# A change to a kernel

A Trainium2 kernel in raw Bass. Each change is traced through the code before it is run; then its result is given, and at the end why.

## The inputs

From the reference program:

~~~python
D_MODEL = 1024
BATCH = 1
SEQ = 512
DEPTH = 2
A_HEADS = 4
A_HEAD_DIM = 256
A_WIDTH = A_HEADS * A_HEAD_DIM
A_CHUNK = 64
CONV_WIDTH = 4
B_GROUPS = 4
B_GROUP_DIM = 256
B_WIDTH = B_GROUPS * B_GROUP_DIM
POOL_WINDOWS = (2, 4, 8, 16)
C_HEADS = 16
C_HEAD_DIM = 64
C_WIDTH = C_HEADS * C_HEAD_DIM
KV_RANK = 256
IDX_HEADS = 4
IDX_DIM = 64
TOP_K_MAX = 256
Q_BLOCK = 128
NUM_BUCKETS = 32
MAX_DISTANCE = 128
EPS = 1e-6
N_EVEN = (DEPTH + 1) // 2
N_ODD = DEPTH // 2
EVEN_SPLITS = (A_WIDTH, A_WIDTH, A_WIDTH, A_WIDTH, A_WIDTH, 2 * A_HEADS, B_WIDTH, B_WIDTH)
EVEN_IN = sum(EVEN_SPLITS)
ODD_SPLITS = (C_WIDTH, KV_RANK, IDX_HEADS * IDX_DIM, IDX_DIM, IDX_HEADS, C_WIDTH)
ODD_IN = sum(ODD_SPLITS)
N_MIXERS = 2
N_HEADS = 16
HEAD_DIM = 64
ATTN_WIDTH = N_HEADS * HEAD_DIM
A_KV_HEADS = 2
A_WINDOW = 128
B_KV_HEADS = 2
CMP_BLOCK = 32
CMP_STRIDE = 16
CMP_HIDDEN = 256
SEL_BLOCK = 64
SEL_TOPK = 16
SEL_LOCAL = 2
B_WINDOW = 512
REL_BUCKETS = 32
REL_MAX_DIST = 1024
def setup_inputs(seed=0):
    out = dict(first_inputs(seed))
    for name, value in second_inputs(seed + 1).items():
        if name != "x":
            out[name + "_2"] = value
    return out
def setup_inputs(seed=0):
    import zlib
    import numpy as np
    out = dict(_drawn_inputs(seed))
    spreads = {}
    factors = {'e_g_head': 5.278,
     'e_s_pool': 6.232,
     'o_norm': 4.941,
     'o_g_kv': 8.0,
     'o_g_q': 8.0,
     'o_g_k': 8.0,
     'attn_norm_2': 6.037,
     'a_b_qkv_2': 24.584,
     'a_sinks_2': 64.0,
     'a_b_o_2': 22.432,
     'b_cmp_pos_2': 200.0,
     'rel_table_2': 4.307,
     'ffn_norm_2': 8.0,
     'ffn_w_gu_2': 3.24,
     'ffn_w_down_2': 3.22,
     'b_w_in_2': 8.0,
     'b_cmp_w1_2': 8.0,
     'b_cmp_w2_2': 8.0,
     'b_w_o_2': 8.0}
    for name, (base, spread) in spreads.items():
        noise = np.random.default_rng([zlib.crc32(name.encode()), seed]).standard_normal(out[name].shape)
        drawn = base * np.exp(spread * noise) if base else spread * noise
        out[name] = jnp.asarray(drawn.astype(out[name].dtype))
    for name, factor in factors.items():
        out[name] = (out[name] * factor).astype(out[name].dtype)
    return out
~~~

## The kernel

This version passes the check below. Parts that the changes do not touch are left out, as marked.

~~~python
import math
from contextlib import ExitStack
import numpy as np
import concourse.bass as bass
from concourse import mybir
F32 = mybir.dt.float32
F32R = mybir.dt.float32r
ALU = mybir.AluOpType
ACT = mybir.ActivationFunctionType
AX_X = mybir.AxisListType.X
P = 128
SEQ = 512
DM = 1024
MT = DM // P
# ... lines 15 to 21 left out
NH = 16
# ... lines 23 to 35 left out
        self.sem = sem
# ... lines 37 to 44 left out
        self.wait, self.done = wait, done
# ... lines 46 to 49 left out
class Kernel:
    def __init__(self, nc, dram, ctx):
# ... lines 52 to 54 left out
        self.banks = ctx.enter_context(nc.psum_tensor("banks", [P, 8, 512], F32))
        self.ps = [self.banks[:, i, :] for i in range(8)]
        self.plan = self.weight_plan()
# ... lines 58 to 67 left out
    def load(self, pairs):
        nc, arrived = self.nc, self.sig("small_loads")
        with self.block() as block:
            @block.sync
            def _(sp):
                for dst, src in pairs:
                    sp.dma_start(dst, src, allow_slow_non_contiguous=True).then_inc(arrived.sem, 16)
                sp.wait_ge(arrived.sem, arrived.at(16 * len(pairs)))
        arrived.advance(16 * len(pairs))
    def start_load(self, name, pairs):
        nc, arrived = self.nc, self.sig(name)
        with self.block() as block:
            @block.sync
            def _(sp):
                for dst, src in pairs:
                    sp.dma_start(dst, src, allow_slow_non_contiguous=True).then_inc(arrived.sem, 16)
# ... lines 84 to 89 left out
    def turn(self, tiles, src, dst):
        nc, turned, kept = self.nc, self.sig("tile_turned"), self.sig("tile_kept")
        with self.block() as block:
            @block.tensor
            def _(pe):
                for m in range(tiles):
# ... lines 96 to 100 left out
            def _(dve):
                for m in range(tiles):
                    dve.wait_ge(turned.sem, turned.at(m + 1))
                    nc.vector.tensor_copy(dst(m), self.ps[m % 2][:, :].rearrange("p (t c) -> p t c", t=4)).then_inc(kept.sem, 1)
        turned.advance(tiles)
        kept.advance(tiles)
    def norm(self, c, tiles, src, gain, out, hi=None, lo=None, squares=None, loads=None, wait_loads=False):
# ... lines 108 to 111 left out
        parts = tiles if squares is None else 1
# ... lines 113 to 117 left out
        def on_sp(sp):
            if loads is not None:
                for dst, load in loads[1]:
                    sp.dma_start(dst, load, allow_slow_non_contiguous=True).then_inc(arrived.sem, 16)
        def on_act(act):
            if squares is None:
                for m in range(tiles):
# ... lines 125 to 128 left out
            if hi is not None:
                for m in range(tiles):
                    act.wait_ge(scaled.sem, scaled.at(m + 1))
                    nc.scalar.activation(hi(m), out(m), ACT.Copy).then_inc(high.sem, 1)
# ... lines 133 to 141 left out
        def on_dve(dve):
            dve.wait_ge(summed.sem, summed.at(parts))
            nc.vector.tensor_scalar(rs[:, 0, :], self.ps[2][:, :], 1.0 / (tiles * P), EPS, ALU.mult,
# ... lines 145 to 148 left out
            for m in range(tiles):
# ... lines 150 to 157 left out
            if hi is not None:
                dve.wait_ge(high.sem, high.at(tiles))
                nc.vector.tensor_tensor(lo(tiles - 1), out(tiles - 1), hi(tiles - 1).bitcast(F32),
# ... lines 161 to 163 left out
        def done():
            if squares is None:
                squared.advance(tiles)
# ... lines 167 to 169 left out
            scaled.advance(tiles)
            if hi is not None:
                high.advance(tiles)
                low.advance(tiles)
# ... lines 174 to 185 left out
    def norm_heads(self, x, heads, width, member, spread, gain):
# ... lines 187 to 189 left out
        with ExitStack() as ctx:
            sq = self.xtmp
            rs = self.sb(ctx, f"hrs{self.stage_n}", [heads, 2, 512])
            self.stage_n += 1
            block = ctx.enter_context(self.block())
            @block.scalar
            def _(act):
                for m in range(MT):
                    act.wait_ge(summed.sem, summed.at(m - 1))
                    nc.scalar.activation(sq[:, m % 2, :], x[:, m, :], ACT.Square).then_inc(squared.sem, 1)
                act.wait_ge(root.sem, root.at(1))
                nc.scalar.activation(rs[:, 0, :], rs[:, 0, :], ACT.Sqrt).then_inc(root.sem, 1)
            @block.tensor
            def _(pe):
                for m in range(MT):
                    pe.wait_ge(squared.sem, squared.at(m + 1))
                    nc.tensor.matmul(self.ps[0][0:heads, :], member[:, m, :], sq[:, m % 2, :], start=(m == 0),
                                     stop=(m == MT - 1)).then_inc(summed.sem, 1)
                pe.wait_ge(root.sem, root.at(3))
                for m in range(MT):
                    pe.wait_ge(scaled.sem, scaled.at(m - 1))
                    nc.tensor.matmul(self.ps[1 + m % 2][:, :], spread[:, m, :], rs[:, 1, :], start=True,
                                     stop=True).then_inc(out.sem, 1)
            @block.vector
            def _(dve):
                dve.wait_ge(summed.sem, summed.at(MT))
                nc.vector.tensor_scalar(rs[:, 0, :], self.ps[0][0:heads, :], 1.0 / width, EPS, ALU.mult,
                                        ALU.add).then_inc(root.sem, 1)
                dve.wait_ge(root.sem, root.at(2))
                nc.vector.reciprocal(rs[:, 1, :], rs[:, 0, :]).then_inc(root.sem, 1)
                for m in range(MT):
                    dve.wait_ge(out.sem, out.at(m + 1))
                    nc.vector.scalar_tensor_tensor(x[:, m, :], x[:, m, :], gain(m), self.ps[1 + m % 2][:, :], ALU.mult,
                                                   ALU.mult).then_inc(scaled.sem, 1)
# ... lines 224 to 230 stand in the diff
        self.planned += 1
        after_this = self.plan[self.planned] if self.planned < len(self.plan) else None
        _, kc, cpt, pairs, weights, rolled = spec
        U = 2 * cpt
        L = [len(steps[0]), len(steps[1])]
        LB = L[0] + L[1]
        raw, whi, wlo = self.raw, self.whi, self.wlo
        landed = [self.sig("weights_landed0"), self.sig("weights_landed1")]
        high, low = self.sig("weights_high"), self.sig("weights_low")
        summed, evac = self.sig("tile_summed"), self.sig("tile_steps")
        pieces = len(weights(0, 0, 0))
        def done_steps(i, j, k):
            return evac.at(i * LB + (L[0] if j else 0) + k)
        def wait_chunk(i, j, half):
            return i * U + j * cpt + half
        def loop(eng, n, body, first=0):
            if rolled and n > first + 1:
                with eng.Fori(first, n) as i:
                    body(i)
            else:
                for i in range(first, n):
                    body(i)
        with ExitStack() as ctx:
            stage = prepare(ctx) if prepare is not None else None
            block = ctx.enter_context(self.block())
            @block.sync
            def _(sp):
                if stage is not None:
                    stage.on_sp(sp)
                def load(i, q):
# ... lines 261 to 273 left out
            def split_chunk(eng, who, slot, k_tiles, weights_here, slot_free, nth):
                a = raw[:, slot, 0:k_tiles, :]
                h, lw = whi[:, slot, 0:k_tiles, :], wlo[:, slot, 0:k_tiles, :]
                if who == "act":
                    eng.wait_ge(landed[slot].sem, weights_here)
                    eng.wait_ge(summed.sem, slot_free)
                    nc.scalar.activation(h, a, ACT.Copy).then_inc(high.sem, 1)
# ... lines 281 to 294 left out
            def after(eng, who, i, j):
                for k, (engine, step) in enumerate(steps[j]):
# ... lines 297 to 300 left out
                    eng.wait_ge(evac.sem, done_steps(i, j, k))
                    step(i, self.ps[j][:, :]).then_inc(evac.sem, 1)
            def splitter(eng, who):
                if stage is not None:
                    (stage.on_act if who == "act" else stage.on_dve)(eng)
                beside = side if who == "dve" and side is not None else (lambda eng, n: None)
# ... lines 307 to 323 left out
                    loop(eng, pairs - 1, body if cpt == 1 else halves_body)
                if cpt == 2:
                    split(eng, who, pairs - 1, 1)
                after(eng, who, pairs - 1, 0)
                beside(eng, 2 * pairs - 2)
                split_next(eng, who)
                after(eng, who, pairs - 1, 1)
                beside(eng, 2 * pairs - 1)
            if any(who == "pool" for step in steps for who, _ in step):
                @block.gpsimd
                def _(pool):
                    def body(i):
                        for j in range(2):
                            after(pool, "pool", i, j)
                    if on_pool is not None:
                        on_pool(pool)
                    loop(pool, pairs, body)
                    pool.wait_ge(evac.sem, evac.at(pairs * LB))
            elif on_pool is not None:
                @block.gpsimd
                def _(pool):
                    on_pool(pool)
            @block.scalar
            def _(act):
                if spread is not None:
                    self.spread_bias(act, *spread)
                splitter(act, "act")
            @block.vector
            def _(dve):
                splitter(dve, "dve")
            @block.tensor
# ... lines 355 to 361 stand in the diff
                            for k in range(kc):
                                kt = half * kc + k
                                if first_pair and j == 0:
                                    stage.wait(pe, kt)
                                first, last = kt == 0, kt == cpt * kc - 1
                                out = self.ps[j][:, :]
                                nc.tensor.matmul(out, wlo[:, slot, k, :], x_hi(kt), start=first, stop=False)
                                nc.tensor.matmul(out, whi[:, slot, k, :], x_lo(kt), start=False, stop=False)
                                ins = nc.tensor.matmul(out, whi[:, slot, k, :], x_hi(kt), start=False, stop=last)
                            ins.then_inc(summed.sem, 1)
                if stage is not None:
                    stage.on_pe(pe)
                    body(0, True)
                loop(pe, pairs, body, 0 if stage is None else 1)
        if stage is not None:
            stage.done()
        for s in landed:
            s.advance(pairs * cpt * 16 * pieces)
        for s in (high, low, summed):
            s.advance(pairs * U)
        evac.advance(pairs * LB)
    def weight_plan(self):
        d = self.d
        ew, ow, aw, bw = d["e_w_in"][0], d["o_w_in"][0], d["a_w_qkv_2"][0], d["b_w_in_2"][0]
        plain = lambda name, w, first, rolled=True: (name, 8, 1, 4, self.columns(w, 8, first, P, 256), rolled)
        key = lambda c: [(c, 64), (c, 64)]
        plan = [
            plain("e_u", ew, 5128), plain("e_v", ew, 2048), plain("e_zb", ew, 6152),
            ("e_qk", 8, 1, 8, self.columns(ew, 8, 0, P, 256), True),
            ("e_gates", 8, 1, 1, self.columns(ew, 8, 5120, 4, 8), False),
            plain("e_o", ew, 3072), plain("e_za", ew, 4096),
            ("e_out", 8, 2, 4, self.columns(d["e_w_out"][0], 8, 0, P, 256), True),
            ("o_ckv_qi", 8, 1, 2, self.columns(ow, 8, 1024, P, 256), False),
            ("o_ki_wi", 8, 1, 1, self.listed(ow, 8, [key(1536), [(1600, 64), (1664, 64)]]), False),
            plain("o_q", ow, 0, False),
            ("o_uk", 2, 1, 4, self.columns(d["o_w_uk"][0], 2, 0, P, 256), True),
# ... lines 398 to 413 stand in the diff
        slot = (j * cpt + half) % 2
        for c0, n, ap in weights(i, j, half):
            sp.dma_start(self.raw[:, slot, 0:kc, c0:c0 + n], ap).then_inc(landed[slot].sem, 16)
    def load_first(self, sp, spec, landed):
        for q in range(2):
            self.load_chunk(sp, spec, landed, 0, q // spec[2], q % spec[2])
    def columns(self, w, kc, first, stride, pair_stride):
        def of(i, j, half):
            src = w[half * kc * P:(half + 1) * kc * P, :]
            return [(0, P, src[:, rows(i * pair_stride + (first + j * stride), P)].rearrange("(k p) c -> p k c", p=P))]
        return of
    def listed(self, w, kc, tiles):
        def of(i, j, half):
            out, at = [], 0
            for c, n in tiles[2 * i + j]:
                out.append((at, n, w[half * kc * P:(half + 1) * kc * P, c:c + n].rearrange("(k p) c -> p k c", p=P)))
                at += n
            return out
        return of
    def keep(self, dst, engine="act"):
        nc = self.nc
        def step(j):
            if engine == "act":
                return [("act", lambda i, ps: nc.scalar.activation(dst(i, j), ps, ACT.Copy))]
            return [("dve", lambda i, ps: nc.vector.tensor_copy(dst(i, j), ps))]
        return [step(0), step(1)]
    def add_to_residual(self, name, x_hi, x_lo, bias=None, prepare=None, spread=None):
        nc, hT, sq = self.nc, self.hT, self.xtmp
        cleared = self.sig("squares_cleared")
        def step(j):
            tile = lambda i: flat(hT[:, rows(i * 2 + j), :])
            if bias is None:
                add = lambda i, ps: nc.vector.tensor_tensor(tile(i), ps, tile(i), ALU.add)
            else:
                add = lambda i, ps: nc.vector.scalar_tensor_tensor(tile(i), ps, bias[:, rows(i * 2 + j)], tile(i),
                                                                   ALU.add, ALU.add)
            return [("dve", add),
                    ("act", lambda i, ps: nc.scalar.activation(sq[:, j, :], tile(i), ACT.Square)),
                    ("pool", lambda i, ps: nc.gpsimd.tensor_tensor(self.squares[:, :], self.squares[:, :], sq[:, j, :],
                                                                   ALU.add))]
# ... lines 454 to 457 left out
        self.dense(name, x_hi, x_lo, [step(0), step(1)], prepare, spread, clear)
    def norm_stream(self, layer, loads=None, wait_loads=False):
        gain, tmp = self.gains[:, layer, :], self.xtmp
        return lambda c: self.norm(c, MT, lambda m: self.hT[:, m, :], lambda m: gain[:, m:m + 1],
                                   lambda m: tmp[:, m % 2, :], lambda m: self.xs_hi[:, m, :],
                                   lambda m: self.xs_lo[:, m, :], None if layer == 0 else self.squares, loads, wait_loads)
    def setup(self):
# ... lines 465 to 479 left out
        with self.block() as block:
            @block.sync
            def _(sp):
                self.load_first(sp, self.plan[0], [self.sig("weights_landed0"), self.sig("weights_landed1")])
# ... lines 484 to 490 left out
        with ExitStack() as c:
            xin = self.sb(c, "xin", [P, QT, DM])
            tab = self.sb(c, "tab", [33, 2, NH])
# ... lines 494 to 505 left out
    def even(self):
        nc, d = self.nc, self.d
        hi, lo = self.xs_hi, self.xs_lo
        xh, xl = (lambda k: hi[:, k, :]), (lambda k: lo[:, k, :])
        with ExitStack() as c:
# ... lines 511 to 513 left out
            small = self.sb(c, "even_small", [P, 96])
            conv, ghead, spool = small[:, 0:64], small[:, 64:72], small[:, 72:80]
            bif = small[0:4, 80:82]
            gain = lambda ap: ap.rearrange("(m p) -> p m", p=P)
            with ExitStack() as c2:
# ... lines 519 to 523 left out
                first_norm = self.norm_stream(0, ("even_loads", [
# ... lines 525 to 529 left out
                self.dense("e_u", xh, xl, self.keep(lambda i, j: flat(u[:, rows(i * 2 + j), :])), first_norm)
                self.arrived("even_loads")
                self.dense("e_v", xh, xl, self.keep(lambda i, j: flat(ha[:, rows(i * 2 + j), :])), spread=(0, (0, 8)),
                           on_pool=lambda pool: self.pool(pool, u, win, cnt, pooled))
# ... lines 534 to 539 left out
            self.dense("e_zb", xh, xl, [gate(0), gate(1)], spread=(0, (8, 8)))
            with ExitStack() as c2:
# ... lines 542 to 545 left out
                with ExitStack() as c3:
                    pad = self.sb(c3, "pad", [P, 2, 516])
                    self.clear(pad[:, :, 0:4])
                    def conv_steps(j):
# ... lines 550 to 553 left out
                        return [("act", lambda i, ps: nc.scalar.activation(pad[:, j, 4:516], ps, ACT.Copy)),
                                ("act", lambda i, ps: nc.scalar.activation(tmp[:, j, :], pad[:, j, 4:516], ACT.Copy,
# ... lines 556 to 559 left out
                    self.dense("e_qk", xh, xl, [conv_steps(0), conv_steps(1)], spread=(1, (0, 8)))
                with ExitStack() as c3:
                    gi = self.sb(c3, "gates", [4, 2, 512])
                    gk = [[("act", lambda i, ps, j=j: nc.scalar.activation(gi[:, j, :], ps[0:4, :], ACT.Identity,
                                                                           bias=bif[:, j:j + 1]))] for j in range(2)]
                    self.dense("e_gates", xh, xl, gk)
                    self.stabilize(c3, gi, acol)
                self.recall(c2, qk, vt, acol, ha)
            gate_o = lambda j: [
                ("act", lambda i, ps: nc.scalar.activation(tmp[:, j, :], ps, ACT.Sigmoid)),
                ("dve", lambda i, ps: nc.vector.tensor_tensor(flat(ha[:, rows(i * 2 + j), :]), tmp[:, j, :],
                                                              flat(ha[:, rows(i * 2 + j), :]), ALU.mult))]
            self.dense("e_o", xh, xl, [gate_o(0), gate_o(1)], spread=(1, (8, 8)))
            with ExitStack() as c2:
                member, spread = self.sb(c2, "member4", [P, MT, 4]), self.sb(c2, "spread4", [4, MT, P])
                self.load([(member[:, :, :], d["c_member4"]), (spread[:, :, :], d["c_spread4"])])
                self.norm_heads(ha, 4, 256, member, spread, lambda m: ghead[:, m:m + 1])
# ... lines 577 to 580 left out
            self.dense("e_za", xh, xl, [gate_z(0), gate_z(1)], spread=(2, (0, 8)))
# ... lines 582 to 584 left out
            self.add_to_residual("e_out", lambda k: y_hi[:, k, :], lambda k: y_lo[:, k, :], prepare=split, spread=(2, (8, 8)))
# ... lines 586 to 591 left out
    def split_tiles(self, n, src, hi, lo):
        nc, high, low = self.nc, self.sig("norm_high"), self.sig("norm_low")
        def on_act(act):
            for m in range(n):
                nc.scalar.activation(hi(m), src(m), ACT.Copy).then_inc(high.sem, 1)
# ... lines 597 to 605 left out
        nothing = lambda eng: None
        return lambda c: Stage(nothing, on_act, nothing, on_dve, wait, done)
    def pool(self, pool, u, win, cnt, pooled):
        nc, step = self.nc, self.sig("pool_step")
        n = 0
        def link(ins):
            nonlocal n
            n += 1
            ins.then_inc(step.sem, 1)
            pool.wait_ge(step.sem, n)
# ... lines 616 to 627 left out
    def mix_pooled(self, wp, pooled, yb):
        nc, mixed, kept = self.nc, self.sig("pool_mixed"), self.sig("pool_kept")
        with self.block() as block:
# ... lines 631 to 641 left out
            def _(act):
                for m in range(MT):
                    act.wait_ge(mixed.sem, m + 1)
                    nc.scalar.activation(yb[:, m, :], self.ps[m % 2][:, :], ACT.Copy).then_inc(kept.sem, 1)
    def stabilize(self, c, gi, acol):
# ... lines 647 to 653 left out
        with self.block() as block:
            @block.scalar
            def _(act):
# ... lines 657 to 660 left out
                nc.scalar.activation(t0, t0, ACT.Ln, bias=1.0).then_inc(row.sem, 1)
# ... lines 662 to 695 left out
    def recall(self, c, qk, vt, acol, ha):
        nc, scratch = self.nc, self.d["s_rows"]
        spread, floors = self.sig("gate_rows_spread"), self.sig("gate_floors_spread")
# ... lines 699 to 710 left out
        with self.block() as block:
            @block.sync
            def _(sp):
                with sp.Fori(0, 4) as h:
                    sp.wait_ge(gaps.sem, h * 4 + CREDIT)
                    sp.dma_start(Mb[:, 0, :], scratch[0, rows(h), :].broadcast_to([P, 512])).then_inc(spread.sem, 16)
                    sp.wait_ge(tail.sem, h * 5 + CREDIT)
                    sp.dma_start(Mb[:, 1, :], scratch[1, rows(h), :].broadcast_to([P, 512])).then_inc(floors.sem, 16)
            @block.scalar
            def _(act):
                with act.Fori(0, 4) as h:
                    act.wait_ge(scores.sem, h * 4 + CREDIT)
                    nc.scalar.activation(kh[:, :, :], qk[:, rows(h * 2 + 8, 2), :], ACT.Copy,
                                         scale=256 ** -0.5).then_inc(k_staged.sem, 1)
                    act.wait_ge(read.sem, h * 3 + CREDIT)
                    nc.scalar.activation(vh[:, :, :], vt[:, :, rows(h * 256, 256)], ACT.Copy).then_inc(v_staged.sem, 1)
# ... lines 727 to 731 left out
            def _(dve):
                with dve.Fori(0, 4) as h:
                    dve.wait_ge(spread.sem, h * 16 + (16 + CREDIT))
# ... lines 735 to 783 left out
    def bias_tables(self, c, tab, hot):
        nc, d = self.nc, self.d
        made, kept, stored = self.sig("bias_made"), self.sig("bias_kept"), self.sig("bias_spread")
        vec = self.sb(c, "vec", [NH, 3, BIAS_L])
        with self.block() as block:
            @block.tensor
            def _(pe):
                pe.wait_ge(self.sig("bias_inputs").sem, self.sig("bias_inputs").at(0))
                for a in range(3):
                    w = tab[:, min(a, 1), :]
                    nc.tensor.matmul(self.banks[0:NH, 2 * a, :], w, hot[:, a, 0:512], start=True, stop=True)
                    ins = nc.tensor.matmul(self.banks[0:NH, 2 * a + 1, 0:P], w, hot[:, a, 512:BIAS_L], start=True, stop=True)
                ins.then_inc(made.sem, 1)
            @block.scalar
            def _(act):
                act.wait_ge(made.sem, 1)
                for a in range(3):
                    nc.scalar.activation(vec[:, a, 0:512], self.banks[0:NH, 2 * a, :], ACT.Copy).then_inc(kept.sem, 1)
                    nc.scalar.activation(vec[:, a, 512:BIAS_L], self.banks[0:NH, 2 * a + 1, 0:P], ACT.Copy).then_inc(kept.sem, 1)
# ... lines 803 to 805 left out
    def spread_bias(self, act, a, heads):
        first, n = heads
        src = bass.AP(tensor=self.d["s_bias"].tensor, offset=(a * NH + first) * BIAS_L, ap=[[BIAS_L, n], [0, P], [1, BIAS_L]])
        act.dma_start(self.d["s_skew"][a, first:first + n], src).then_inc(self.sig("bias_spread").sem, 16)
    def attention(self, q, k, v, keys, n_bias, table, out, grouped, add=False, times=None, mask=None, sink=None,
                  gate=None, bias_at=None):
        nc = self.nc
        LOOPS = NH // 4
        steps = [(half, t) for half in range(2) for t in (3, 1, 2, 0)]
        NS = len(steps)
# ... lines 816 to 825 left out
        n_shifts = 2 if sink is not None else 1
        n_probs = 3 if sink is not None else 2
        n_dens = 1 + (sink is not None) + (gate is not None)
        bias = self.xs[:, :, :, :].bitcast(F32).rearrange("p a b c -> p (a b c)")[:, 0:4 * n_bias]
        bias = bias.rearrange("p (e x n) -> p e x n", e=2, x=2)
        with ExitStack() as c:
# ... lines 832 to 849 left out
            def step(s):
                return steps[s % NS]
            def sel(i, s=0):
                i = i + (-1) if s < 0 else i
                return bass.ds(i, 2, step=4) if grouped else bass.ds(i * 2, 2)
# ... lines 855 to 863 left out
            def _(sp):
                sp.wait_ge(sg("bias_spread").sem, 16 * (1 + 2 * 3))
                for i in range(LOOPS):
                    for half in range(2):
# ... lines 868 to 870 left out
                        src = bass.AP(tensor=self.d["s_skew"].tensor, offset=(table * NH + h) * P * BIAS_L + 127 + 512 - n_bias,
                                      ap=[[BIAS_L - 1, P], [(8 if grouped else 2) * P * BIAS_L, 2], [1, n_bias]])
                        sp.dma_start(bias[:, half], src).then_inc(landed[half].sem, 16)
            @block.tensor
            def _(pe):
                def score(i, s):
                    half, t = step(s)
# ... lines 878 to 881 left out
                    r = slice(64 * half, 64 * half + 64)
# ... lines 883 to 886 left out
                def turn(i, s):
                    _, _, blocks = keys(step(s)[1])
# ... lines 889 to 895 left out
                def mix(i, s):
                    half, t = step(s)
# ... lines 898 to 919 left out
            def _(dve):
                def logit(i, s):
                    half, t = step(s)
# ... lines 923 to 925 left out
                    b = bias[:, half, :, n_bias - nk:n_bias] if bias_at is None else bias[:, half, :, bias_at(t, nk)]
                    if t == steps[0][1]:
# ... lines 928 to 942 left out
                    if sink is not None:
                        sk = sink[:, sel(i), half]
# ... lines 945 to 947 left out
                    if sink is not None:
                        dve.wait_ge(shifts.sem, shifts.at(at * 2 + 1))
                        nc.vector.tensor_tensor(stat(s, 3), sk, stat(s, 1), ALU.add).then_inc(shifts.sem, 1)
                def divide(i, s):
                    half, t = step(s)
# ... lines 953 to 956 left out
                    if sink is not None:
# ... lines 958 to 971 left out
                def finish(i, s):
                    half, t = step(s)
                    r = slice(64 * half, 64 * half + 64)
# ... lines 975 to 992 left out
            def _(act):
                def exp(i, s):
                    _, nk, _ = keys(step(s)[1])
                    act.wait_ge(shifts.sem, shifts.at((i * NS + (s + 1)) * n_shifts))
                    for x in range(2):
                        pr = probs_of[s % 4][:, x, 0:nk]
                        nc.scalar.activation(pr, pr, ACT.Exp, bias=st[:, s % 4, 1, x:x + 1],
                                             accum_out=st[:, s % 4, 2, x:x + 1]).then_inc(probs.sem, 1)
                    if sink is not None:
                        nc.scalar.activation(stat(s, 4), stat(s, 3), ACT.Exp).then_inc(probs.sem, 1)
                def keep(i, s):
                    _, _, blocks = keys(step(s)[1])
# ... lines 1005 to 1007 left out
                    nc.scalar.activation(turned_of[s % 2][0:r, 0:w], T[s % 2][0:r, 0:w], ACT.Copy).then_inc(kept.sem, 1)
                def stage_values(i, half):
                    act.wait_ge(mixed.sem, mixed.at(i * NS + (4 * half + 4 - NS)))
                    src = v[:, :, rows(i * 256, 256)].rearrange("p t (x e d) -> p t x e d", x=2, e=2)
                    nc.scalar.activation(vs[:, :, :, half, :], src[:, :, :, half, :], ACT.Copy).then_inc(v_staged.sem, 1)
                def body(i, j, first, last):
                    if j == 0:
                        act.wait_ge(scores.sem, scores.at(i * NS))
                        nc.scalar.activation(qs[:, :, :], q[:, sel(i), :], ACT.Copy, scale=HD ** -0.5).then_inc(staged.sem, 1)
                        if not grouped:
                            nc.scalar.activation(ks[:, :, :], k[:, sel(i), :], ACT.Copy).then_inc(staged.sem, 1)
# ... lines 1019 to 1031 left out
        for sgn, k in ((logits, n_logits), (peaks, 0 if sink is None else 1), (shifts, n_shifts), (probs, n_probs), (dens, n_dens),
# ... lines 1033 to 1037 left out
    def odd(self):
        nc, d = self.nc, self.d
        hi, lo = self.xs_hi, self.xs_lo
        xh, xl = (lambda k: hi[:, k, :]), (lambda k: lo[:, k, :])
        with ExitStack() as c:
            oT = self.sb(c, "oT_o", [P, MT, 512])
            with ExitStack() as c2:
                qT = self.sb(c2, "qT", [P, MT, 512])
                kT = self.sb(c2, "kT", [P, MT, 512])
# ... lines 1047 to 1049 left out
                with ExitStack() as c3:
                    ckv = self.sb(c3, "ckv", [P, 2, 512])
                    small = self.sb(c3, "odd_small", [P, 4])
                    member, spread = self.sb(c3, "member", [P, MT, NH]), self.sb(c3, "spread", [NH, MT, P])
# ... lines 1054 to 1058 left out
                    gq, gk, gkv = small[:, 0:1], small[:, 1:2], small[:, 2:4]
                    one = lambda ap: ap.rearrange("(p a) -> p a", a=1)
                    odd_norm = self.norm_stream(1, ("odd_loads", [
                        *((small[64 * s:64 * s + 64, k:k + 1], one(d[nm][0])) for s in range(2)
                          for k, nm in enumerate(("o_g_q", "o_g_k"))),
                        (gkv, d["o_g_kv"][0].rearrange("(m p) -> p m", p=P)), (member[:, :, :], d["c_member"]),
                        (spread[:, :, :], d["c_spread"]), (later[:, :], d["c_later"])]))
                    qi, ki, wi, wit = kT[:, 0:2, :], kT[:, 2, :], kT[:, 3, :], kT[:, 4, :].rearrange("p (t c) -> p t c", t=QT)
                    dsts = [ckv[:, 0, :], ckv[:, 1, :], qi[:, 0, :], qi[:, 1, :]]
                    self.dense("o_ckv_qi", xh, xl, self.keep(lambda i, j: dsts[2 * i + j]), odd_norm)
                    self.dense("o_ki_wi", xh, xl, self.keep(lambda i, j: (ki, wi)[j]))
# ... lines 1070 to 1072 left out
                    self.dense("o_q", xh, xl, self.keep(lambda i, j: flat(qT[:, rows(i * 2 + j), :])),
                               side=self.cut_highest(index, top))
                    self.norm_heads(qT, NH, HD, member, spread, lambda m: gq)
# ... lines 1076 to 1078 left out
                    self.dense("o_uk", lambda k: ch[:, k, :], lambda k: cl[:, k, :],
                               self.keep(lambda i, j: flat(kT[:, rows(i * 2 + j), :])), latent_norm)
                    self.norm_heads(kT, NH, HD, member, spread, lambda m: gk)
                    vF = oT
                    self.dense("o_uv", lambda k: ch[:, k, :],
                               lambda k: cl[:, k, :], self.keep(lambda i, j: flat(vF[:, rows(i * 2 + j), :])))
                    self.turn(MT, lambda m, t: vF[:, m, t * P:(t + 1) * P], lambda m: vt[:, :, m * P:(m + 1) * P])
                    silu = lambda j: [("act", lambda i, ps: nc.scalar.activation(flat(zT[:, rows(i * 2 + j), :]), ps, ACT.Silu))]
                    self.dense("o_z", xh, xl, [silu(0), silu(1)], side=self.cut_highest(index, top))
                    self.mask_rest(index, mask)
                self.attention(qT, kT, vt, self.causal, 512, 0, oT, False, times=zT,
                               mask=lambda t, nk: mask[:, t:t + 1, 0:nk].broadcast_to([P, 2, nk]))
# ... lines 1091 to 1139 left out
    def cut_highest(self, index, top):
# ... lines 1141 to 1143 left out
        marked.advance(MT * 3)
        def side(dve, n):
            for t in range(1, QT):
                dve.wait_ge(marked.sem, n * 3 + (mb + t - 3))
                nc.vector.max(top[:, t, :], index[t][:, :]).then_inc(found.sem, 1)
            for t in range(1, QT):
                dve.wait_ge(found.sem, n * 3 + (fb + t))
                nc.vector.match_replace(index[t][:, :], top[:, t, :], index[t][:, :], CUT).then_inc(marked.sem, 1)
        return side
    def mask_rest(self, index, mask):
        nc, done = self.nc, self.sig("idx_masked")
        with self.block() as block:
            @block.vector
            def _(dve):
                for t in range(1, QT):
                    nc.vector.tensor_scalar(index[t][:, :], index[t][:, :], CUT, 1.0, ALU.is_equal,
                                            ALU.subtract).then_inc(done.sem, 1)
                for t in range(1, QT):
                    dve.wait_ge(done.sem, t)
                    nc.vector.tensor_scalar(mask[:, t, 0:(t + 1) * P], index[t][:, :], -NEG, None, ALU.mult)
    def project_out(self, c, oT, name, bias=None):
        o_hi = self.sb(c, f"o_hi{self.stage_n}", [P, MT, 512], F32R)
        o_lo = self.sb(c, f"o_lo{self.stage_n}", [P, MT, 512], F32R)
        self.stage_n += 1
        split = self.split_tiles(MT, lambda m: oT[:, m, :], lambda m: o_hi[:, m, :], lambda m: o_lo[:, m, :])
        self.add_to_residual(name, lambda k: o_hi[:, k, :], lambda k: o_lo[:, k, :], bias, split)
    def windowed(self):
        nc, d = self.nc, self.d
        hi, lo = self.xs_hi, self.xs_lo
        xh, xl = (lambda k: hi[:, k, :]), (lambda k: lo[:, k, :])
# ... lines 1174 to 1186 stand in the diff
                vF = self.sb(c2, "vF_w", [P, 512])
                vt = self.sb(c2, "vt_w", [P, QT, P])
# ... lines 1189 to 1198 stand in the diff
                self.attention(qT, kT, lambda b, r, x: vt[0:r, b, x * HD:(x + 1) * HD], keys, 256, 1, oT, True,
                               sink=sink.rearrange("p (a e) -> p a e", e=2))
            self.project_out(c, oT, "a_out", bias=bo)
    def feed_forward(self, layer):
        nc, d = self.nc, self.d
        w, wd = d["ffn_w_gu_2"][layer], d["ffn_w_down_2"][layer]
        hi, lo = self.xs_hi, self.xs_lo
        T = DFF // P
        with ExitStack() as c:
            a_hi = self.sb(c, f"a_hi{layer}", [P, T, 512], F32R)
            a_lo = self.sb(c, f"a_lo{layer}", [P, T, 512], F32R)
            tmp = self.sb(c, f"ff_tmp{layer}", [P, 2, 512])
            gate = [("act", lambda i, ps: nc.scalar.activation(tmp[:, 0, :], ps, ACT.Silu))]
            up = [("dve", lambda i, ps: nc.vector.tensor_tensor(tmp[:, 1, :], ps, tmp[:, 0, :], ALU.mult)),
                  ("act", lambda i, ps: nc.scalar.activation(flat(a_hi[:, rows(i), :]), tmp[:, 1, :], ACT.Copy)),
                  ("dve", lambda i, ps: nc.vector.tensor_tensor(flat(a_lo[:, rows(i), :]), tmp[:, 1, :],
                                                                flat(a_hi[:, rows(i), :]).bitcast(F32), ALU.subtract))]
            self.dense(f"ff_gu{layer}", lambda k: hi[:, k, :], lambda k: lo[:, k, :], [gate, up],
                       self.norm_stream(4 + layer))
            self.add_to_residual(f"ff_down{layer}", lambda k: a_hi[:, k, :], lambda k: a_lo[:, k, :])
    def sparse(self):
        nc, d = self.nc, self.d
        hi, lo = self.xs_hi, self.xs_lo
        xh, xl = (lambda k: hi[:, k, :]), (lambda k: lo[:, k, :])
        with ExitStack() as c:
            oT = self.sb(c, "oT_s", [P, MT, 512])
            with ExitStack() as c2:
                qT = self.sb(c2, "qT_s", [P, MT, 512])
                kT = self.sb(c2, "kT_s", [P, 2, 2, 512])
                vt = self.sb(c2, "vt_s", [P, 2, QT, P])
                gt = self.sb(c2, "gt_s", [P, QT, P])
                kcT = self.sb(c2, "kcT", [P, 2, 32])
                vc = self.sb(c2, "vc", [32, 2, HD])
                seen = self.sb(c2, "seen", [P, 1])
                with ExitStack() as c3:
                    w1 = self.sb(c3, "cmp_w1", [P, 2, 16, 256])
                    w2 = self.sb(c3, "cmp_w2", [P, 2, 2, P])
                    pos = self.sb(c3, "cmp_pos", [P, 2, 16])
                    w2d = d["b_cmp_w2_2"][0].rearrange("s (m p) c -> s p m c", p=P)
                    sparse_norm = self.norm_stream(3, ("compress_loads", [(seen[:, :], d["c_seen"])] + [pair for s in range(2) for pair in (
                        (pos[:, s], d["b_cmp_pos_2"][0, s].rearrange("(j e) c -> (e c) j", e=2)),
                        (w1[:, s], d["b_cmp_w1_2"][0, s].rearrange("(j p) c -> p j c", p=P)),
                        (w2[:, s, :, 0:HD], w2d[s]), (w2[:, s, :, HD:P], w2d[s]))]))
# ... lines 1242 to 1254 stand in the diff
                    self.compress(c3, cT, w1, w2, pos, kcT, vc)
                self.scale_rows(gt[:, 0, :], seen)
                gates = gt[:, :, 80:128].rearrange("p t (a e g) -> p t a e g", e=2, g=3)
                gate = lambda g: lambda pairs, half, t: gates[:, t, pairs, half, g]
                def cmp_keys(t):
                    n = 8 * t + 7
                    return 0, n, [(0, n)]
                self.attention(qT, kcT, lambda b, r, x: vc[0:r, x, :], cmp_keys, 512, 2, oT, True, gate=gate(0),
                               bias_at=lambda t, nk: slice(415 - P * t, 416 - P * t + 16 * (nk - 1), 16))
                for s in range(2):
                    self.attention(qT, kT[:, s], lambda b, r, x: vt[0:r, s, b, x * HD:(x + 1) * HD], self.causal, 512,
                                   2, oT, True, add=True, gate=gate(1 + s))
            self.project_out(c, oT, "b_out")
    def scale_rows(self, gt, seen):
        nc, done = self.nc, self.sig("rows_scaled")
        with self.block() as block:
            @block.vector
            def _(dve):
                g = gt[:, 80:128].rearrange("p (h g) -> p h g", g=3)[:, :, 0]
                nc.vector.tensor_scalar(g, g, seen[:, 0:1], None, ALU.mult).then_inc(done.sem, 1)
    def compress(self, c, cT, w1, w2, pos, kcT, vc):
        nc = self.nc
        N = 2 * NCMP
        blk = self.sb(c, "cmp_blk", [P, 2, 16, N])
        hid = self.sb(c, "cmp_hid", [P, 2, 2 * N])
        arg = self.sb(c, "cmp_arg", [P, 2, 2 * N])
        built, made, step = self.sig("cmp_built"), self.sig("cmp_made"), self.sig("cmp_step")
        second = self.sig("cmp_second")
        h0, a0 = hid[:, :, :], arg[:, :, :]
        with self.block() as block:
            @block.vector
            def _(dve):
                for s in range(2):
                    for half in range(2):
                        r = slice(64 * half, 64 * half + 64)
                        for h in range(2):
                            x = cT[r, s, h, :].rearrange("p (b j e) -> p e j b", j=8, e=2)
                            for b in range(2):
                                ins = nc.vector.tensor_tensor(
                                    blk[r, s, 8 * b:8 * b + 8, NCMP * h:NCMP * (h + 1)], x[:, half, :, b:b + NCMP],
                                    pos[r, s, 8 * b:8 * b + 8].rearrange("p (j a) -> p j a", a=1).broadcast_to([64, 8, NCMP]),
# ... lines 1296 to 1298 left out
                nc.vector.tensor_copy(h0, self.banks[:, 0:2, 0:2 * N]).then_inc(step.sem, 1)
                dve.wait_ge(step.sem, 1)
                nc.vector.tensor_tensor(a0, h0, h0, ALU.mult).then_inc(step.sem, 1)
                dve.wait_ge(step.sem, 2)
                nc.vector.tensor_scalar(a0, a0, 0.044715, 1.0, ALU.mult, ALU.add).then_inc(step.sem, 1)
                dve.wait_ge(step.sem, 3)
                nc.vector.tensor_tensor(a0, a0, h0, ALU.mult).then_inc(step.sem, 1)
                dve.wait_ge(step.sem, 5)
                nc.vector.tensor_tensor(h0, a0, h0, ALU.mult).then_inc(step.sem, 1)
# ... lines 1308 to 1311 left out
            def _(act):
                act.wait_ge(step.sem, 4)
                nc.scalar.activation(a0, a0, ACT.Sigmoid, scale=2 * math.sqrt(2 / math.pi)).then_inc(step.sem, 1)
            @block.tensor
            def _(pe):
# ... lines 1317 to 1323 left out
                pe.wait_ge(step.sem, 6)
# ... lines 1325 to 1367 left out
def _constants():
# ... lines 1369 to 1371 left out
    member = (feature[:, :, None] // HD == np.arange(NH)).astype(np.float32)
    member4 = (feature[:, :, None] // 256 == np.arange(4)).astype(np.float32)
    return {
        "c_ident": np.eye(P, dtype=np.float32),
        "c_one": np.ones((1, NH), np.float32),
        "c_member": member, "c_spread": member.transpose(2, 1, 0).copy(),
        "c_member4": member4, "c_spread4": member4.transpose(2, 1, 0).copy(),
        "c_pool": np.broadcast_to(cnt, (P, 4, SEQ)).copy(),
# ... lines 1380 to 1385 left out
def kernel(**inputs):
# ... lines 1387 to 1393 left out
    dram["s_bias"] = nc.dram_tensor("s_bias", (3, NH, BIAS_L), F32, kind="Internal").ap()
    dram["s_skew"] = nc.dram_tensor("s_skew", (3, NH, P, BIAS_L), F32, kind="Internal").ap()
# ... lines 1396 to 1400 left out
~~~

## The check

Each version is built for the chip and then run in the instruction-level simulator with its race detector on. The run must end, and the outputs must be finite and agree with the reference within bounds. A version can fail by a data race, a semaphore race, a deadlock, NaN or inf, wrong values, a read of memory that it has not written, or a refusal by the build. The simulator fills memory that was never written with NaN and refuses most reads of bytes that still belong to an earlier tile.

## Change 1, to the kernel above

~~~diff
--- before.py
+++ after.py
@@ -224,7 +224,7 @@
         for s in (squared, summed, out, scaled):
             s.advance(MT)
         root.advance(3)
-    def dense(self, name, x_hi, x_lo, steps, prepare=None, spread=None, on_pool=None, side=None):
+    def dense(self, name, x_hi, x_lo, steps, prepare=None, spread=None, on_pool=None, side=None, readers=(1, 1)):
         nc = self.nc
         spec = self.plan[self.planned]
         assert spec[0] == name, (spec[0], name)
@@ -355,7 +355,7 @@
             def _(pe):
                 def body(i, first_pair=False):
                     for j in range(2):
-                        pe.wait_ge(evac.sem, done_steps(i, j, 1 - LB))
+                        pe.wait_ge(evac.sem, done_steps(i, j, readers[j] - LB))
                         for half in range(cpt):
                             slot = (j * cpt + half) % 2
                             pe.wait_ge(low.sem, low.at(wait_chunk(i, j, half) + 1))
@@ -398,16 +398,14 @@
             ("o_uv", 2, 1, 4, self.columns(d["o_w_uv"][0], 2, 0, P, 256), True),
             plain("o_z", ow, 1604, False), plain("o_out", d["o_w_out"][0], 0),
             plain("a_q", aw, 0),
-            ("a_kv", 8, 1, 2, self.listed(aw, 8, [key(1024), key(1088), [(1152, 64), (1216, 64)],
-                                                  [(1152, 64), (1216, 64)]]), False),
+            ("a_kv", 8, 1, 1, self.columns(aw, 8, 1024, P, 256), False),
             plain("a_out", d["a_w_o_2"][0], 0)]
         ffn = lambda n: [
             (f"ff_gu{n}", 8, 1, DFF // P, self.columns(d["ffn_w_gu_2"][n], 8, 0, DFF, P), True),
             (f"ff_down{n}", 11, 2, 4, self.columns(d["ffn_w_down_2"][n], 11, 0, P, 256), True)]
         kv = lambda n: 1024 + P * n
-        tiles = [key(kv(n) + 64 * h) for n in (0, 1, 2, 4) for h in range(2)]
-        tiles += [[(kv(n), 64), (kv(n) + 64, 64)] for n in (3, 5)] + [[(1712, 64), (1776, 64)]] * 2
-        return (plan + ffn(0) + [plain("b_q", bw, 0), ("b_rest", 8, 1, 6, self.listed(bw, 8, tiles), False),
+        tiles = [[(c, P)] for c in (kv(0), kv(1), kv(2), kv(4), kv(3), kv(5), 1712, 1712)]
+        return (plan + ffn(0) + [plain("b_q", bw, 0), ("b_rest", 8, 1, 4, self.listed(bw, 8, tiles), False),
                                  plain("b_out", d["b_w_o_2"][0], 0)] + ffn(1))
     def load_chunk(self, sp, spec, landed, i, j, half):
         _, kc, cpt, _, weights, _ = spec
@@ -1174,13 +1172,11 @@
         with ExitStack() as c:
             oT = self.sb(c, "oT_w", [P, MT, 512])
             small = self.sb(c, "win_small", [P, 40])
-            bq, bk, bv, bo, sink = small[:, 0:8], small[:, 8:10], small[:, 10:11], small[:, 11:19], small[:, 20:36]
+            bq, bk, bv, bo, sink = small[:, 0:8], small[:, 8:9], small[:, 10:11], small[:, 11:19], small[:, 20:36]
             b = d["a_b_qkv_2"][0]
             col = lambda ap: ap.rearrange("(m p) -> p m", p=ap.shape[0] if ap.shape[0] < P else P)
-            window_norm = self.norm_stream(2, ("window_loads", [(bq, col(b[0:1024])), (bv, col(b[1152:1280])), (bo, col(d["a_b_o_2"][0])),
-                       (sink, d["a_sinks_2"].broadcast_to([P, NH]))]
-                      + [(small[64 * s:64 * s + 64, 8 + g:9 + g], col(b[1024 + 64 * g:1088 + 64 * g]))
-                         for s in range(2) for g in range(2)]), wait_loads=True)
+            window_norm = self.norm_stream(2, ("window_loads", [(bq, col(b[0:1024])), (bk, col(b[1024:1152])), (bv, col(b[1152:1280])), (bo, col(d["a_b_o_2"][0])),
+                       (sink, d["a_sinks_2"].broadcast_to([P, NH]))]), wait_loads=True)
             with ExitStack() as c2:
                 qT = self.sb(c2, "qT_w", [P, MT, 512])
                 kT = self.sb(c2, "kT_w", [P, 2, 512])
@@ -1189,10 +1185,12 @@
                 step = lambda j: [("act", lambda i, ps: nc.scalar.activation(
                     flat(qT[:, rows(i * 2 + j), :]), ps, ACT.Identity, bias=bq[:, rows(i * 2 + j)]))]
                 self.dense("a_q", xh, xl, [step(0), step(1)], window_norm)
-                dst = [(kT[:, 0, :], bk[:, 0:1]), (kT[:, 1, :], bk[:, 1:2]), (vF[:, :], bv), (vF[:, :], bv)]
-                step2 = lambda j: [("act", lambda i, ps: nc.scalar.activation(dst[2 * i + j][0], ps, ACT.Identity,
-                                                                              bias=dst[2 * i + j][1]))]
-                self.dense("a_kv", xh, xl, [step2(0), step2(1)])
+                def key_part(g, to):
+                    r = slice(64 * g, 64 * g + 64)
+                    return ("act", lambda i, ps: nc.scalar.activation(kT[64 * to:64 * to + 64, g, :], ps[r, :], ACT.Identity,
+                                                                      bias=bk[r, :]))
+                values = [("act", lambda i, ps: nc.scalar.activation(vF[:, :], ps, ACT.Identity, bias=bv))]
+                self.dense("a_kv", xh, xl, [[key_part(g, to) for g in range(2) for to in range(2)], values], readers=(4, 1))
                 self.turn(1, lambda m, t: vF[:, t * P:(t + 1) * P], lambda m: vt[:, :, :])
                 def keys(t):
                     return (0, P, [(0, P)]) if t == 0 else ((t - 1) * P, 2 * P, [(t - 1, P), (t, P)])
@@ -1242,13 +1240,18 @@
                     self.dense("b_q", xh, xl, self.keep(lambda i, j: flat(qT[:, rows(i * 2 + j), :])), sparse_norm)
                     cT = self.sb(c3, "cmpT", [P, 2, 2, 512])
                     vF = self.sb(c3, "vF_s", [P, 3, 512])
-                    dsts = [dst[:, h, :] for dst in (cT[:, 0], cT[:, 1], kT[:, 0], kT[:, 1]) for h in range(2)]
-                    dsts += [vF[:, 0, :], vF[:, 1, :], vF[:, 2, :], vF[:, 2, :]]
-                    def step(j):
+                    both = [cT[:, 0], cT[:, 1], kT[:, 0], kT[:, 1]]
+                    plain = [vF[:, 0, :], vF[:, 1, :], vF[:, 2, :], vF[:, 2, :]]
+                    def quarter(j, n):
+                        g, to = n // 2, n % 2
                         def f(i, ps):
-                            return nc.scalar.activation(dsts[2 * i + j], ps, ACT.Sigmoid if 2 * i + j >= 10 else ACT.Copy)
-                        return [("act", f)]
-                    self.dense("b_rest", xh, xl, [step(0), step(1)])
+                            tile = 2 * i + j
+                            if tile < 4:
+                                return nc.scalar.activation(both[tile][64 * to:64 * to + 64, g, :], ps[64 * g:64 * g + 64, :], ACT.Copy)
+                            at = slice(P * n, P * n + P)
+                            return nc.scalar.activation(plain[tile - 4][:, at], ps[:, at], ACT.Sigmoid if tile >= 6 else ACT.Copy)
+                        return ("act", f)
+                    self.dense("b_rest", xh, xl, [[quarter(j, n) for n in range(4)] for j in range(2)], readers=(4, 4))
                     outs = [vt[:, 0], vt[:, 1], gt[:, :, :]]
                     self.turn(3, lambda m, t: vF[:, m, t * P:(t + 1) * P], lambda m: outs[m])
                     self.arrived("compress_loads")
~~~

### Trace

1. The hunks in order.
 - `dense` gains `readers=(1, 1)`.
 - The PE wait becomes `done_steps(i, j, readers[j] - LB)`; it touches semaphore `evac` and PSUM banks 0 and 1.
 - `weight_plan`: `a_kv` goes from 2 pairs of listed tiles to 1 pair of `columns`; `b_rest` goes from 6 pairs to 4, one 128-column piece per tile.
 - `windowed` loads: `bk` shrinks to column 8, with one DMA for it.
 - `windowed` steps: four ACT copies of half a bank into `kT`, one into `vF`; `readers=(4, 1)`.
 - `sparse` steps: four ACT copies per tile into `cT`, `kT` or `vF`; `readers=(4, 4)`.

2. The default value. `readers[j] - LB` with `(1, 1)` is `1 - LB`, the old expression. Every `dense` call that gives no `readers` keeps its wait, including the rolled ones, where only a Python constant is added. This closes at once.

3. Does PE overwrite a bank that ACT still reads in `b_rest`? L = [4, 4], so LB = 8. With counts relative to the base, pair 0 waits for -4 at j = 0 and for 0 at j = 1, so neither blocks. Pair 1, j = 0: 8 + 4 - 8 = 4, which is all four quarters of pair 0, tile 0. Pair 1, j = 1: 8 + 4 + 4 - 8 = 8, all quarters of tile 1. Pair 2 waits for 12 and 16; pair 3 for 20 and 24. Each step carries `.then_inc(evac.sem, 1)` on the ACT instruction itself, so the count means completed reads, and `eng.wait_ge(evac.sem, done_steps(i, j, k))` makes the steps finish one at a time. Had the default 1 been kept, pair 1 would start at 1 with three reads left; `readers=(4, 4)` closes that hazard.

4. The same for `a_kv`: L = [4, 1], LB = 5, pairs = 1. The waits are -5 + 4 = -1 for j = 0 and -5 + 4 + 1 = 0 for j = 1. A relative target below zero is met by the base. There is no second trip into either bank, so nothing is overwritten. `turn` writes banks 0 and 1 afterwards, in a later block. `evac.advance(pairs * LB)` adds 5, which equals 4 + 1 increments; for `b_rest` it adds 32 = 4 * 8.

5. Can the longer chain deadlock? In `after`, the steps of tile (i, j) wait for done counts i*LB + offset + k. For `b_rest` i = 1: tile 0 waits 8, 9, 10, 11; tile 1 waits 12 to 15; all on ACT, in list order. PE for (1, 0) needs 4, produced by ACT's `after` of (0, 0), which itself needs the matmuls of (0, 0). Splits need `summed` from an older use of the slot. The lines of `after` that wait on `summed` and the body of `splitter` are left out, but the printed tail calls `after(eng, who, pairs - 1, 0)`, then `split_next`, then `after(..., 1)`. Four ACT steps in one call add no engine to the cycle. No step of ACT waits on a PE tile later than its own.

6. Do pieces and loads agree? `pieces = len(weights(0, 0, 0))` is now 1 for both plans, since `columns` returns one triple and every `tiles` entry is `[(c, P)]`. `load_chunk` issues one DMA of +16 per chunk into `raw[:, slot, 0:kc, 0:128]`, and `landed` advances by pairs * 1 * 16 per slot: 16 for `a_kv`, 64 for `b_rest`. Each slot receives one chunk per pair with cpt = 1. The `listed` lookup reaches `tiles[2 * 3 + 1]`, index 7 of 8. `key` remains used by `o_ki_wi`, so no name is lost. A one-pair plan with cpt = 1, `False`, is run by `loop` as `range(0, 1)`, and on the splitter side no loop trip comes before the printed tail.

7. Are the columns right? `a_kv` tile 0 is 1024 + 0 to 1151, both key heads; tile 1 is 1152 to 1279, the values. The old list had heads at 1024 and 1088, and values in two pieces 1152 and 1216. `b_rest`: kv(n) = 1024 + 128n; the tiles are kv 0, 1, 2, 4, 3, 5 and 1712 twice, the old order with each head pair merged. The old gate tile joined 1712 and 1776, so 128 contiguous columns give the same rows.

8. Do the copies place the heads as before? The old `kT[:, 0, :]` held head 0 on partitions 0 to 63 and again on 64 to 127. The new writes are g = 0, to = 0 and 1, from `ps[0:64]`; then g = 1 from `ps[64:128]` to both halves of `kT[:, 1, :]`. All 128 partitions of both columns are written. In `sparse`, n = 0 to 3 gives (g, to) = (0,0), (0,1), (1,0), (1,1), the same four quarters of `both[tile]` for tiles 0 to 3: `cT[:, 0]`, `cT[:, 1]`, `kT[:, 0]`, `kT[:, 1]`. The closures take `g`, `to`, `j`, `n` as function parameters, so none binds late; `i` is an integer because the plan is unrolled.

9. Tiles 4 to 7: `plain[tile - 4][:, at]` with at = 0:128, 128:256, 256:384, 384:512 covers all 512 columns of `vF`. Sigmoid applies from tile 6, where `plain[2]` begins, matching the old index 10 of 12. Tiles 6 and 7 write the same values to `vF[:, 2, :]`; tile 7's first step waits for i*LB + 4, after tile 6's four steps. No unordered double write remains.

10. Is an ACT copy from PSUM partitions 0-63 to SBUF partitions 64-127 legal? Input and output are separate operands, each with 64 partitions starting at 0 or 64. The Trainium skill's SBUF page says that an operand's partitions come from dim 0, with one start address per operand and one channel count per instruction; nothing there ties the output start to the input start. Dim 0 steps one row here. The bias `bk[r, :]` starts on the input's partition. The source dtype is fp32 from PSUM and the write goes to SBUF, so the PSUM write rule is not involved. A builder refusal of the shift is a residual doubt, with no printed line for it.

11. Bias contents. `col(b[1024:1152])` has p = 128 and gives [128, 1]: bias of head 0 on partitions 0-63, head 1 on 64-127. `bk[r, :]` with r = 64g picks head g for both copies, as the old duplicated columns did. Column 9 is no longer written, and no printed line reads it. The load list falls from 8 to 5 entries; `on_sp` iterates `loads[1]`. The count waited for is in left-out lines of `norm`.

12. First reads. `compress` reads both halves of `cT[r, s, h, :]`, filled by pairs 0 and 1 in step 8. `turn(3, ...)` reads `vF` 0 to 2, filled in step 9; `turn(1, ...)` reads `vF_w`, filled by `values`. All are in blocks after the `dense` that writes them. No buffer grows.

13. Weighing. No ordering, index or coverage fault follows from the steps. The riskiest new access is the repeated ACT read of one PSUM bank before PE reuses it, closed by `done_steps(i, j, readers[j] - LB)` with 4. The partition-shifted copy is the next risk. The forecast is a pass.

Verdict before the run: it passes the check (chance of passing: 90 in 100).

### Result

The version passed the check. It also gave the right result on a Trainium2 chip.

## Why change 1 passed

A near version failed with a data race:

~~~text
PsumBankConflict: PSUM bank conflict (core 0): PE WRITE(banks) and the earlier Activation READ(banks) both use PSUM bank 0, partitions 0-31, and nothing orders them: the earlier instruction is Activation instruction #858 and engine PE is only synchronized with Activation instructions through #857.
Prior Instruction I-10119 : ACT Activation wait:S[tile_steps]>=470 out=[dt.float32@cmpT_set+131072:[[2048, 64], [1, 512]]] in=[dt.float32@banks_set:[[4096, 64], [1, 512]], 0, 1, 0] func=ActivationFunctionType.Copy  update:S[tile_steps]++1
[cut]
~~~

From that version to this one:

~~~diff
--- before.py
+++ after.py
@@ -225,5 +225,5 @@
             s.advance(MT)
         root.advance(3)
-    def dense(self, name, x_hi, x_lo, steps, prepare=None, spread=None, on_pool=None, side=None):
+    def dense(self, name, x_hi, x_lo, steps, prepare=None, spread=None, on_pool=None, side=None, readers=(1, 1)):
         nc = self.nc
         spec = self.plan[self.planned]
@@ -356,5 +356,5 @@
                 def body(i, first_pair=False):
                     for j in range(2):
-                        pe.wait_ge(evac.sem, done_steps(i, j, 1 - LB))
+                        pe.wait_ge(evac.sem, done_steps(i, j, readers[j] - LB))
                         for half in range(cpt):
                             slot = (j * cpt + half) % 2
@@ -1191,5 +1191,5 @@
                                                                       bias=bk[r, :]))
                 values = [("act", lambda i, ps: nc.scalar.activation(vF[:, :], ps, ACT.Identity, bias=bv))]
-                self.dense("a_kv", xh, xl, [[key_part(g, to) for g in range(2) for to in range(2)], values])
+                self.dense("a_kv", xh, xl, [[key_part(g, to) for g in range(2) for to in range(2)], values], readers=(4, 1))
                 self.turn(1, lambda m, t: vF[:, t * P:(t + 1) * P], lambda m: vt[:, :, :])
                 def keys(t):
@@ -1252,5 +1252,5 @@
                             return nc.scalar.activation(plain[tile - 4][:, at], ps[:, at], ACT.Sigmoid if tile >= 6 else ACT.Copy)
                         return ("act", f)
-                    self.dense("b_rest", xh, xl, [[quarter(j, n) for n in range(4)] for j in range(2)])
+                    self.dense("b_rest", xh, xl, [[quarter(j, n) for n in range(4)] for j in range(2)], readers=(4, 4))
                     outs = [vt[:, 0], vt[:, 1], gt[:, :, :]]
                     self.turn(3, lambda m, t: vF[:, m, t * P:(t + 1) * P], lambda m: outs[m])
~~~

The easiest place to break is `b_rest`. Each PSUM tile now has four ACT readers, while PE reuses the bank for the next pair. With LB = 8, `pe.wait_ge(evac.sem, done_steps(i, j, readers[j] - LB))` and `readers=(4, 4)` make PE wait at pair 1, j = 0 for 8 + 4 - 8 = 4 counts: all four copies of tile 0.

The near version had `1 - LB`, so the target was 1: the first copy only. Its message fits: the read is 64 partitions from the start of bank 0, and the output offset 131072 = 64 * 2048 is partition 64 of `cmpT`. That is quarter n = 1 (g = 0, to = 1) of tile 0. PE is ordered only through #857, likely quarter n = 0. The PE instruction is not named; likely it is a matmul of pair 1, j = 0.

The deciding rule is in the message: one bank, partitions 0-31, nothing orders them. The Trainium skill's PSUM page likewise calls a TensorE write with a ScalarE read on one bank and quadrant a collision. In other `dense` calls the default keeps the old wait. `a_kv` has one pair, so its `readers` guards no second trip. The passing version also ran correctly on a chip; the near one on a chip is not run.

The trace in hindsight. The forecast was right. Step 3 decided it, and even computed the near version's target: "pair 1 would start at 1 with three reads left". Step 4 has a false detail: "`turn` writes banks 0 and 1 afterwards". After `a_kv` the call is `turn(1, ...)`, whose copy uses `self.ps[m % 2]` with m = 0, so bank 0 alone; its finding stands. Step 12 also has a false detail: `cT` is not "filled by pairs 0 and 1". With `tile = 2 * i + j`, pair 0 (tiles 0 and 1) fills `cT[:, 0]` and `cT[:, 1]`, and pair 1 fills `kT`; the finding that `cT` is fully written before `compress` stands. Step 5 rested on left-out lines of `after` and `splitter`, and step 11 on the left-out wait in `norm`; the pass settles both for this version. Step 10's doubt about copying partitions 0-63 to 64-127 is settled by the build, the simulator run and the chip run.

To carry over. When one PSUM tile's single evacuation is split into several reads, recompute the writer's reuse wait so that it counts the last read of that bank, and check it at the second trip through the loop.
